# A change to a kernel

A Trainium2 kernel in raw Bass. Each change is traced through the code before it is run; then its result is given, and at the end why.

## The inputs

From the reference program:

~~~python
D_MODEL = 1024
BATCH = 1
SEQ = 1024
DEPTH = 1
CHUNK = 64
Q_BLOCK = 128
SB_HEAD_DIM = 64
SB_HEADS = (D_MODEL // 2) // SB_HEAD_DIM
SB_WIDTH = SB_HEADS * SB_HEAD_DIM
GLA_HEADS = 4
GLA_DV = (D_MODEL // 2) // GLA_HEADS
GLA_DK = GLA_DV // 2
GLA_VWIDTH = GLA_HEADS * GLA_DV
GLA_KWIDTH = GLA_HEADS * GLA_DK
GLA_GATE_RANK = 16
GLA_TAU = 16.0
MIX_WIDTH = SB_WIDTH + GLA_VWIDTH
D_FF = 2816
CONV_WIDTH = 3
N_MOD = 6
EPS = 1e-6
IN_SPLITS = (SB_WIDTH, SB_WIDTH, SB_WIDTH,
             GLA_KWIDTH, GLA_KWIDTH, GLA_VWIDTH,
             GLA_VWIDTH, GLA_GATE_RANK)
IN_WIDTH = sum(IN_SPLITS)
HEAD_DIM = 64
SWA_HEADS = 8
SWA_KV_HEADS = 2
SWA_WINDOW = 128
DSA_HEADS = 8
DSA_KV_RANK = 128
IDX_HEADS = 8
IDX_DIM = 64
IDX_TOPK_MAX = 256
DSA_QBLOCK = 128
REL_BUCKETS = 32
REL_MAX_DIST = 128
N_SELF_HEADS = SWA_HEADS + DSA_HEADS
MEM_LEN = 256
MEM_HEADS = 4
MEM_HEAD_DIM = D_MODEL // MEM_HEADS
D_FF_2 = 4 * D_MODEL
DN_ALPHA = (2.0 * DEPTH) ** 0.25
LN_EPS = 1e-5
def setup_inputs(seed=0):
    out = dict(first_inputs(seed))
    for name, value in second_inputs(seed + 1).items():
        if name != "x":
            out[name + "_2"] = value
    return out
def setup_inputs(seed=0):
    import zlib
    import numpy as np
    out = dict(_drawn_inputs(seed))
    spreads = {}
    factors = {'g_gla_out': 6.221,
     'g_norm2': 3.825,
     'b_conv': 7.446,
     'ln_emb_b_2': 4.741,
     'b_in_2': 8.0,
     'swa_sinks_2': 59.432,
     'dsa_kv_norm_g_2': 8.0,
     'idx_k_ln_g_2': 8.0,
     'idx_k_ln_b_2': 8.0,
     'b_o_2': 6.518,
     'ln1_b_2': 5.226,
     'xa_bq_2': 64.0,
     'xa_bkv_2': 8.0,
     'xa_bo_2': 6.676,
     'ln2_b_2': 5.478,
     'b_up_2': 8.0,
     'b_down_2': 8.0,
     'ln3_b_2': 5.589}
    for name, (base, spread) in spreads.items():
        noise = np.random.default_rng([zlib.crc32(name.encode()), seed]).standard_normal(out[name].shape)
        drawn = base * np.exp(spread * noise) if base else spread * noise
        out[name] = __import__('jax').numpy.asarray(drawn.astype(out[name].dtype))
    for name, factor in factors.items():
        out[name] = (out[name] * factor).astype(out[name].dtype)
    return out
~~~

## The kernel

This version passes the check below. Parts that the changes do not touch are left out, as marked.

~~~python
from contextlib import ExitStack
import numpy as np
import concourse.bass as bass
from concourse import mybir
from concourse.alu_op_type import AluOpType as ALU
F = mybir.dt.float32
R = mybir.dt.float32r
U32 = mybir.dt.uint32
I32 = mybir.dt.int32
BF = mybir.dt.bfloat16
ACT = mybir.ActivationFunctionType
AX = mybir.AxisListType.X
ds = bass.ds
P = 128
S = 1024
D = 1024
NT = S // P
KT = D // P
CW = 256
# ... lines 20 to 23 left out
SB_HEADS, HD = 8, 64
# ... lines 25 to 30 left out
SWA_HEADS, SWA_GROUP = 8, 4
DSA_HEADS, DC = 8, 128
TOPK = 256
BUCKETS, MAX_DIST = 32, 128
MEM, MEM_HEADS, MEM_HD = 256, 4, 256
# ... lines 36 to 41 stand in the diff
        self.named, self.used_sems = {}, []
        self.psum = ctx.enter_context(nc.psum_tensor("psum", [P, 8 * 512], F))
        self.bank = [self.psum[:, 512 * b:512 * b + 512] for b in range(8)]
        self.x = self.sb(ctx, "residual", [P, NT, D])
        self.x_at = nc.sbuf_base - 4 * NT * D
        self.ident = self.sb(ctx, "ident", [P, P])
        self.stats = self.sb(ctx, "x_stats", [P, NT, 12])
        self.w_raw_at = nc.sbuf_base
        self.w_raw = [self.sb(ctx, f"w_raw{s}", [P, KT * CW]) for s in range(2)]
        self.w_hl_at = nc.sbuf_base
        self.w_hl = [self.sb(ctx, f"w_hl{s}", [P, 2, KT * CW], R) for s in range(2)]
        self.w_hi, self.w_lo = ([w[:, part, :] for w in self.w_hl] for part in range(2))
        names = ("w_loaded", "w_hi_done", "w_ready", "lin_mm", "lin_evac", "lin_stored")
        self.wsem = {n: [self.sem(f"{n}{s}") for s in range(2)] for n in names}
        self.wbase = {n: [0, 0] for n in names}
        self.next_slot = 0
        self.used_sems = []
    def sb(self, ctx, name, shape, dt=F):
        self.named[name] = self.named.get(name, 0) + 1
        if self.named[name] > 1:
            name = f"{name}_{self.named[name]}"
        return ctx.enter_context(self.nc.sbuf_tensor(name, shape, dt))
    def over(self, name, shape, dt, offset):
        self.named[name] = self.named.get(name, 0) + 1
        return self.nc.alloc_sbuf_tensor_at(f"{name}_{self.named[name]}", shape, dt, offset=offset)
    def w_hl_offset(self, s, part, n):
        return self.w_hl_at + 4 * ((2 * s + part) * KT * CW + n)
    def sem(self, name):
        handle = self.nc.alloc_semaphore(name=name)
        self.used_sems.append(handle)
        return handle
# ... lines 73 to 83 left out
    def scratch(self, name, shape):
        return self.nc.dram_tensor(name, shape, F, kind="Internal").ap()
def rows(ap, n=P):
    return ap.rearrange("(a n) -> a n", a=1).broadcast_to([n, ap.shape[0]])
# ... lines 88 to 95 left out
def setup(k, band_rows):
    nc, d = k.nc, k.dram
    c = ExitStack()
    made, rel_in, rel_mm, rel_out = (k.sem(x) for x in ("ident_made", "rel_in", "rel_mm", "rel_out"))
    stored = k.sem("band_rows_stored")
# ... lines 101 to 132 left out
class ModulationRows:
    RING = 6
    def __init__(self, k, c, keep):
        d = self.d = k.dram
        self.k, self.n = k, 6 * KT
        self.acc = k.sb(keep, "ada_acc", [P, self.n])
        self.turned_rows = k.sb(keep, "ada_rows", [4 * KT, P])
        self.crow = k.sb(c, "ada_c", [P, D])
        self.ring = [k.sb(c, f"ada_w{s}", [P, D]) for s in range(self.RING)]
        self.bias = k.sb(c, "ada_b", [P, self.n])
        self.gains = k.sb(c, "ada_g", [P, 2 * KT])
        self.c_in, self.small_in, self.c_ready, self.one_added = (
            k.sem("ada_" + x) for x in ("c_in", "small_in", "c_ready", "one_added"))
        self.loaded = [k.sem(f"ada_loaded{s}") for s in range(self.RING)]
        self.prod, self.summed = k.sem("ada_prod"), k.sem("ada_summed")
# ... lines 148 to 151 left out
    def load(self, e, n):
        reached(e, self.summed, n - self.RING + 1)
        e.dma_start(self.ring[n % self.RING][:, :], self.d["w_ada"][n, :, :]).then_inc(self.loaded[n % self.RING], 16)
# ... lines 155 to 170 left out
        sem = lambda x: k.sem(f"n1_{x}")
        (aggr, aggregated, squared, ms_done, eps_made, std_done, rstd_done, normed, turned, copied, cols_done, hi, shifted, lo) = (
            sem(x) for x in ("aggr", "aggregated", "squared", "ms", "eps_made", "std", "rstd", "normed", "turned", "copied", "cols", "hi",
                             "shifted", "lo"))
# ... lines 175 to 178 left out
        std = k.sb(c, "n1_std", [P, NT])
        rstd = k.sb(c, "n1_rstd", [P, NT])
# ... lines 181 to 281 left out
class Linear:
    def __init__(self, k, w, n, kind, hh=None, hl=None, width=CW, tokens=S, banks=None, first_slot=None, halves_first=False):
        self.k, self.w, self.n, self.kind, self.hh, self.hl = k, w, n, kind, hh, hl
        self.width, self.tokens = width, tokens
        self.banks = (2 * tokens // S if tokens == S else 0) * 2 if kind == "T" else tokens // (2 * P)
        if tokens < S:
            self.banks = 1
        self.banks = banks or self.banks
        self.base = {name: list(v) for name, v in k.wbase.items()}
        self.early_done = {"load": 0, "hi": 0, "lo": 0}
        self.s0 = self.first_slot = k.next_slot if first_slot is None else first_slot
        k.next_slot = self.s0 ^ n % 2
        self.halves_first, self.begun = halves_first, {}
        self.uses = [0, 0]
        for s in range(2):
            uses = self.uses[s] = (n + 1 - (s ^ self.s0)) // 2
            for name, step in (("w_loaded", 16), ("w_hi_done", 1), ("w_ready", 1), ("lin_mm", self.banks),
                               ("lin_evac", self.banks)):
                k.wbase[name][s] += step * uses
# ... lines 301 to 315 left out
    def load(self, sp, c, i, s):
        if not self.own("load", c):
            return
        sp.wait_ge(*self.at("w_ready", s, i))
        sp.dma_start(self.k.w_raw[s][:, 0:KT * self.width], self.w[c, :, :]).then_inc(self.k.wsem["w_loaded"][s], 16)
# ... lines 321 to 344 left out
    def bank_products(self, pe, s, b):
        k, W, T = self.k, self.width, self.tokens
# ... lines 347 to 402 left out
class FirstStick:
    def __init__(self, k, at, qkT):
        self.qkT = qkT
        self.kk, self.k_hi, self.q_split, self.q = (
            k.over(f"stick_{n}", [P, S], R if n in ("k_hi", "q_split") else F, at + 4 * S * j)
            for j, n in enumerate(("k", "k_hi", "q_split", "q")))
        self.k_lo = k.over("stick_k_lo", [P, S], R, at)
        self.limit, self.unit = (k.over(f"stick_{n}", [P, P], BF, at + 16 * S + 2 * P * j)
                                 for j, n in enumerate(("limit", "unit")))
        self.loaded, self.his, self.los, self.made = (k.sem("stick_" + n) for n in ("loaded", "his", "los", "made"))
    def load(self, sp):
        for r in range(2):
            half = slice(r * HD, (r + 1) * HD)
            sp.dma_start(self.kk[half, :], self.qkT[SB_HEADS * HD:(SB_HEADS + 1) * HD, :]).then_inc(self.loaded, 16)
            sp.dma_start(self.q[half, :], self.qkT[0:HD, :]).then_inc(self.loaded, 16)
# ... lines 418 to 430 left out
    def split(self, pool):
# ... lines 432 to 436 left out
        pool.tensor_tensor(self.q_split[HD:P, :], self.q[HD:P, :], self.q_split[HD:P, :].bitcast(F),
# ... lines 438 to 448 stand in the diff
        if bias is not None:
            bt = k.sb(c, f"{name}_bias", [P, 2 * n] if kind == "T" else [P, n * width])
        with nc.Block() as block:
            @block.sync
            def _(sp):
                if bias is not None:
                    sp.dma_start(bt[:, :], bias if kind == "T" else rows(bias)).then_inc(bias_in, 16)
                if stick is not None:
# ... lines 457 to 463 stand in the diff
                        sp.dma_start(dst[:, ds(c * width, width)].rearrange("(i p) n -> p i n", p=P),
                                     stage[s][:, :].rearrange("p (i n) -> p i n", i=NT)).then_inc(stored[s], 16)
                pairs, s0 = n // 2, lin.s0
                if pairs:
# ... lines 468 to 473 left out
                            store(2 * i + s - 2, i - 1, s ^ s0)
# ... lines 475 to 480 stand in the diff
                    store(2 * pairs - 2 + s, pairs - 1, s ^ s0)
# ... lines 482 to 486 left out
                      .then_inc(mod_stored, 16)
# ... lines 488 to 494 stand in the diff
                if mods is None:
# ... lines 496 to 578 left out
def project_residual(k, name, lin, gate=None, bias=None, ahead=None):
# ... lines 580 to 630 left out
def residual_norm(k, name, src, lin, kind, gain, shift, hh, hl, ahead, gate=None, gate_row=None, bias=None, before=None, aside=None,
                  aside_done=None, y_at=None):
# ... lines 633 to 636 left out
        sem = lambda x: k.sem(f"{name}_{x}")
# ... lines 638 to 648 left out
        std = k.sb(c, f"{name}_std", [P, NT])
        rstd = k.sb(c, f"{name}_rstd", [P, NT])
# ... lines 651 to 656 left out
        first, last = lin.s0, (n - 1) % 2 ^ lin.s0
# ... lines 658 to 876 left out
    def __init__(self, k, name, uses, w_up, w_down):
        self.k, self.uses, self.first = k, uses, (w_up[0, :, :], w_up[1, :, :])
        self.first_slot, self.begun = 0, 0
        self.up_mm = k.nc.alloc_semaphore(name=f"up_mm_{name}")
        self.early_done = {"load": 0, "hi": 0, "lo": 0}
        self.base = {name: list(v) for name, v in k.wbase.items()}
        for s in range(2):
            k.wbase["w_loaded"][s] += 16 * uses[s]
            k.wbase["w_hi_done"][s] += uses[s]
            k.wbase["w_ready"][s] += uses[s]
# ... lines 887 to 901 left out
    def load(self, sp, s, use, src):
        if self.own("load", s, use):
            sp.wait_ge(*self.at("w_ready", s, use))
            sp.dma_start(self.k.w_raw[s][:, :], src).then_inc(self.k.wsem["w_loaded"][s], 16)
# ... lines 906 to 920 left out
        f, half = b % 2, b // 2
# ... lines 922 to 931 left out
    tile, half = out // 2, out % 2
# ... lines 933 to 946 left out
def ffn_conv(k, wt, w_up, w_down, conv, hh, hl, hh_at, hl_at, gate, low_at, lin, g_final, ln_gain, ln_shift, x_kept, a_kept):
    nc = k.nc
    G, PLAIN, H, PAD = NF1, 3, 512, 2
# ... lines 950 to 952 left out
        sem = lambda n: k.sem("ffn1_" + n)
# ... lines 954 to 959 left out
        std = k.sb(c, "ffn1_std", [P, NT])
        rstd = k.sb(c, "ffn1_rstd", [P, NT])
# ... lines 962 to 966 left out
        raw = k.over("ffn1_raw", [P, 2, PAD + S], F, t_at)
# ... lines 968 to 1011 left out
        tapped, partly, conved, silued, mult = (sem(n) for n in ("tapped", "partly", "conved", "silued", "mult"))
        stored = [sem(f"a_stored{s}") for s in range(2)]
# ... lines 1014 to 1548 left out
    G, PLAIN, H = F2C, 3, 512
# ... lines 1550 to 1552 left out
        sem = lambda n: k.sem("ffn2_" + n)
# ... lines 1554 to 1559 left out
        std = k.sb(c, "ffn2_std", [P, NT])
        rstd = k.sb(c, "ffn2_rstd", [P, NT])
        eps = k.sb(c, "ffn2_eps", [P, 1])
        X = [k.over(f"ffn2_x{j}", [P, 4, H], F, f_at + 8 * KB * j) for j in range(2)]
# ... lines 1564 to 1612 left out
        (bias_in, biased, scaled, x_saved, eps_made) = (
            sem(n) for n in ("bias_in", "biased", "scaled", "x_saved", "eps_made"))
# ... lines 1615 to 1624 left out
        rows_in, stats_done, aggr, std_done, gained, rstd_done, ready, stored = (
            sem(n) for n in ("rows_in", "stats", "aggr", "std", "gained", "rstd", "ready", "stored"))
# ... lines 1627 to 2147 left out
        for lag, stage in stages:
# ... lines 2149 to 2157 left out
        for lag, stage in stages:
# ... lines 2159 to 2162 left out
        for lag, stage in stages:
            if 0 <= m - lag < n:
                stage(m - lag)
def reached(e, sem, value):
    if not isinstance(value, int) or value > 0:
        e.wait_ge(sem, value)
def stick_breaking(k, qkT, v, mix, lin, lin_dst, mod_stored, first):
    nc = k.nc
    with ExitStack() as c:
        sem = lambda n: k.sem("sb_" + n)
        q = k.sb(c, "sb_q", [P, S])
        q_split = [first.q_split, k.sb(c, "sb_q_split1", [P, S], R)]
        at = nc.sbuf_base
# ... lines 2176 to 2178 left out
        LW = lin.width
# ... lines 2180 to 2185 left out
        stage = [k.over(f"sb_stage{s}", [P, NT // 2, LW], F, k.w_hl_offset(s, 1, KT * LW)) for s in range(2)]
        lin_stored = [sem(f"lin_stored{s}") for s in range(2)]
        hi_lo = sem("hi_lo")
        made = sem("limit_made")
        loaded = [sem(f"loaded{s}") for s in range(2)]
        v_in = [sem(f"v_in{s}") for s in range(2)]
        stored = [sem(f"stored{s}") for s in range(2)]
        z_done, rest_done, beta_done, scanned, w_done, turned, wT_done, pv, out, his, los = (
            sem(n) for n in ("z", "rest", "beta", "scanned", "w", "turned", "wT", "pv", "out", "his", "los"))
        N = SB_HEADS * NT
# ... lines 2196 to 2201 left out
                def load(h):
                    s = h % 2
                    reached(sp, out, NT * (h - 1))
                    for r in range(2):
                        sp.dma_start(kk[s][r * HD:(r + 1) * HD, :],
                                     qkT[(SB_HEADS + h) * HD:(SB_HEADS + h + 1) * HD, :]).then_inc(loaded[s], 16)
                    reached(sp, los, 2 * h - 3)
                    for r in range(2):
                        sp.dma_start(q[r * HD:(r + 1) * HD, :], qkT[h * HD:(h + 1) * HD, :]).then_inc(loaded[s], 16)
# ... lines 2211 to 2375 left out
def gla(k, gqT, pn, gf, w_fg, b_fg, g_out, mix, ahead=None):
# ... lines 2377 to 2380 left out
        sem = lambda n: k.sem("gla_" + n)
        qT = k.sb(c, "gla_qT", [P, 2, S])
# ... lines 2383 to 2406 left out
        stored = [sem(f"stored{s}") for s in range(2)]
# ... lines 2408 to 2591 left out
    return hot
# ... lines 2593 to 2599 stand in the diff
        H, QT = SWA_HEADS, NT // 2
        U = 2 * H
        p = [k.sb(c, f"swa_p{s}", [P, QT, 2 * P]) for s in range(2)]
        at = nc.sbuf_base
# ... lines 2604 to 2614 left out
        band, sink = [head.band, k.sb(c, "swa_band1", [P, 2 * P])], head.sink
# ... lines 2616 to 2625 left out
        q_in = [sem(f"q_in{s}") for s in range(2)]
        band_in = [sem(f"band_in{s}") for s in range(2)]
        stored = [sem(f"stored{s}") for s in range(2)]
# ... lines 2629 to 2636 left out
        with nc.Block() as block:
            @block.sync
            def _(sp):
                def load(h):
                    s = h % 2
                    reached(sp, q_split_done, h - 2)
                    if h > 1:
                        for r in range(2):
                            sp.dma_start(q[s][r * HD:(r + 1) * HD, :], qT[h * HD:(h + 1) * HD, :])\
                              .then_inc(q_in[s], 16)
                    reached(sp, logit, 5 * (h - 1))
                    sp.dma_start(band[s][:, :], bands(h)).then_inc(band_in[s], 16)
                load(1)
                sp.wait_ge(made, 1)
                for g in range(2):
                    sp.dma_start(vv[:, :, g, 0:HD], va[:, g * HD:(g + 1) * HD].rearrange("(i p) n -> p i n", p=P))\
                      .then_inc(v_in, 16)
                for r in range(2):
                    sp.dma_start(kk[1][r * HD:(r + 1) * HD, :], kT[HD:2 * HD, :]).then_inc(k_in, 16)
# ... lines 2656 to 2666 stand in the diff
                pool.memset(p[0][:, 0, 0:P], NEG).then_inc(made, 1)
                pool.memset(minus[:, :], NEG).then_inc(made, 1)
                def split_q(h):
                    s = h % 2
                    pool.wait_ge(q_rounded, h)
                    pool.tensor_tensor(q_split[s][HD:P, :], q[s][HD:P, :], q_split[s][HD:P, :].bitcast(F),
                                       ALU.subtract).then_inc(q_split_done, 1)
# ... lines 2674 to 2718 left out
            def _(act):
# ... lines 2720 to 2739 left out
                def mask(j):
# ... lines 2741 to 2756 left out
            def _(dve):
# ... lines 2758 to 2813 left out
                def output(u):
# ... lines 2815 to 2821 left out
                    if u % 2 == 0:
                        reached(dve, stored[h % 2], 16 * (h // 2))
                    dve.tensor_tensor(o[h % 2][:, QT * (u % 2):QT * (u % 2) + QT, :], vs(u)[:, :, 0:HD],
# ... lines 2825 to 2840 stand in the diff
        rms = k.sb(c, "idx_rms", [P, NT])
# ... lines 2842 to 2856 stand in the diff
        block_of = lambda first, i: k.bank[first + i // 4][:, (i % 4) * P:(i % 4 + 1) * P]
# ... lines 2858 to 2873 stand in the diff
                for i in range(NT):
                    mm = pe.transpose(block_of(0, i), raw[:, i * P:(i + 1) * P], k.ident[:, :])
                mm.then_inc(cb_turned, 1)
                pe.wait_ge(ik_steps, 2 * NT + 2)
                for i in range(NT):
                    mm = pe.transpose(block_of(4, i), twice[:, i, :, :].rearrange("p r d -> p (r d)"), k.ident[:, :])
                mm.then_inc(ikT_mm, 1)
# ... lines 2881 to 2884 left out
                def scores(n):
# ... lines 2886 to 2891 left out
                    if i == 0:
                        pe.wait_ge(q_lo, h + 1)
                    reached(pe, r_done, n - 3)
                    for a in range(0, L, 512):
                        b = min(L, a + 512)
                        for part in (ik_hi, ik_lo):
                            mm = pe.matmul(zs(n, a, b), q_split[h % 2][:, i * P:(i + 1) * P], part[:, a:b],
                                           start=part is ik_hi, stop=part is ik_lo)
                    mm.then_inc(z_done, 1)
# ... lines 2901 to 2910 stand in the diff
                act.wait_ge(cb_turned, 1)
                for i in range(NT):
                    reached(act, sq, i)
                    act.activation(junk[:, :], block_of(0, i), ACT.Square, scale=DC ** -0.5, accum_out=ms[:, i:i + 1])\
# ... lines 2915 to 2937 left out
            def _(pool):
                pool.memset(eps[:, :], LN_EPS).then_inc(eps_made, 1)
                for h in range(DSA_HEADS):
                    pool.wait_ge(q_hi, h + 1)
                    pool.tensor_tensor(q_split[h % 2][HD:P, :], q[h % 2][HD:P, :],
                                       q_split[h % 2][HD:P, :].bitcast(F), ALU.subtract).then_inc(q_lo, 1)
                pool.wait_ge(q_lo, DSA_HEADS)
                for i in range(NT):
                    blk = score[:, i, i * P:(i + 1) * P]
                    pool.wait_ge(added, N - NT + i + 1)
                    pool.affine_select(out=blk, in_=blk, compare_op=ALU.is_ge, fill=NEG, base=0,
                                       pattern=[[-1, P]], channel_multiplier=1).then_inc(masked, 1)
# ... lines 2950 to 2956 stand in the diff
                for i in range(NT):
                    dve.bn_aggr(mv[:, i, :], st[:, i, :]).then_inc(aggr, 1)
                dve.wait_ge(std, 1)
                dve.reciprocal(rstd[:, :], rstd[:, :]).then_inc(rstd_done, 1)
                dve.wait_ge(rstd_done, 1)
                for i in range(NT):
                    dve.tensor_scalar(ik[:, i, :], ik[:, i, :], mv[:, i, 0:1], rstd[:, i:i + 1],
                                      ALU.subtract, ALU.mult).then_inc(ik_steps, 1)
                dve.wait_ge(ik_steps, NT)
# ... lines 2966 to 2969 left out
                for r_ in range(2):
                    dve.tensor_tensor(twice[:, :, r_, :], ik[:, :, :],
                                      bi[:, :].rearrange("p (a d) -> p a d", a=1).broadcast_to([P, NT, HD]),
                                      ALU.add).then_inc(ik_steps, 1)
# ... lines 2974 to 2976 left out
                for i in range(NT):
                    dve.scalar_tensor_tensor(out=cn[:, i, :], in0=block_of(0, i), scalar=rms[:, i:i + 1], in1=gc[:, :],
                                             op0=ALU.mult, op1=ALU.mult).then_inc(cn_done, 1)
# ... lines 2980 to 2992 stand in the diff
                    else:
                        dve.wait_ge(added, n - NT + 1)
                        dve.scalar_tensor_tensor(out=score[:, i, 0:L], in0=r[n % 2][:, 0:L],
                                                 scalar=iw[:, i, h:h + 1], in1=score[:, i, 0:L],
# ... lines 2997 to 2999 left out
SELECTED = ON_DVE + ON_ACT
EARLY_TIES = 3
ALONE = TOPK // P
class FirstHead:
    def __init__(self, k, at, qT, kT, band, sinks):
        self.k, self.qT, self.kT, self.band_of, self.sinks = k, qT, kT, band, sinks
        names = ("k0", "k_hi0", "q0", "q_split0")
        self.kk, self.k_hi, self.q, self.q_split = (
            k.over("first_" + n, [P, S], R if n in ("k_hi0", "q_split0") else F, at + 4 * S * (j + 2))
            for j, n in enumerate(names))
        self.k_lo = k.over("first_k_lo0", [P, S], R, at + 8 * S)
        self.q_next = k.over("first_q1", [P, S], F, at + 40 * S)
        self.band = k.over("first_band0", [P, 2 * P], F, at + 44 * S)
        self.sink = k.over("first_sink", [P, SWA_HEADS], F, at + 45 * S)
    def load(self, sp, done):
        for r in range(2):
            half = slice(r * HD, (r + 1) * HD)
            sp.dma_start(self.kk[half, :], self.kT).then_inc(done, 16)
            sp.dma_start(self.q[half, :], self.qT[0:HD, :]).then_inc(done, 16)
            sp.dma_start(self.q_next[half, :], self.qT[HD:2 * HD, :]).then_inc(done, 16)
        sp.dma_start(self.band[:, :], self.band_of).then_inc(done, 16)
        sp.dma_start(self.sink[:, :], rows(self.sinks)).then_inc(done, 16)
def select_top(k, score, jobs, mem, b_v, hh, hl, kept, head, pick_at):
# ... lines 3023 to 3028 left out
    with ExitStack() as c:
        sem = lambda x: k.sem("top_" + x)
# ... lines 3031 to 3034 left out
        over = k.sb(c, "top_over", [P, na])
# ... lines 3036 to 3042 left out
        ahead = tuple(range(T0)) + tiles[0:EARLY_TIES]
        picks = [k.over(f"top_pick{m}", [P, (i + 1) * P], F, pick_at + 4 * P * sum(j + 1 for j in ahead[0:m]))
                 for m, i in enumerate(ahead)]
        stage = [k.sb(c, f"top_stage{j}", [P, S]) for j in range(2)]
        bq = k.sb(c, "top_bias_q", [P, 2 * lin_q.n])
        bk = k.sb(c, "top_bias_k", [P, 2 * lin_k.n])
        step, counted, thr_set, signed, chosen, masked = (
            sem(x) for x in ("step", "counted", "thr_set", "signed", "chosen", "masked"))
# ... lines 3051 to 3053 left out
        stored = [sem(f"stored{j}") for j in range(2)]
# ... lines 3055 to 3059 left out
        for lin in (lin_k, lin_v):
# ... lines 3061 to 3064 left out
        after = [(5 * (m + 1)) // 2 + 2 if m < 2 * lin_q.n else 26 + (3 * (m - 2 * lin_q.n)) // 2
                 for m in range(len(pieces))]
        with nc.Block() as block:
# ... lines 3068 to 3072 left out
                def load(m):
                    if m < len(steps):
                        lin, ch, i, sl = steps[m]
                        lin.load(sp, ch, i, sl)
# ... lines 3077 to 3207 left out
            def _(dve):
# ... lines 3209 to 3260 left out
                for t, i in enumerate(tiles[0:EARLY_TIES]):
# ... lines 3262 to 3270 left out
                                                     in1=same[:, 0:L], op0=ALU.is_le, op1=ALU.mult))
# ... lines 3272 to 3305 stand in the diff
        vs = lambda n, lo, hi: k.bank[6 + n % 2][:, lo:hi]
        key_bank = lambda half: k.bank[1 + 2 * half]
        col = lambda name, n: st[name][:, n:n + 1]
# ... lines 3309 to 3316 stand in the diff
                    for r in range(2):
# ... lines 3318 to 3326 stand in the diff
                        load(h + 2)
                    elif ahead and h + 2 == H:
                        ahead.early(sp, "load", 2)
                    sp.wait_ge(out, NT * (h + 1))
# ... lines 3331 to 3336 stand in the diff
                pool.memset(vv[:, :, :, HD:HD + 1], 1.0).then_inc(made, 1)
                for h in range(H):
                    s = h % 2
                    pool.wait_ge(k_rounded, h + 1)
                    if h:
                        pool.wait_ge(q_split_done, h)
                    pool.tensor_tensor(k_lo[s][:, :], kk[s][:, :], k_hi[s][:, :].bitcast(F), ALU.subtract)\
                        .then_inc(k_split, 1)
                    pool.wait_ge(q_rounded, h + 1)
# ... lines 3346 to 3437 left out
            def _(dve):
                for t in range(NT):
                    dve.wait_ge(v_mm, t + 1)
# ... lines 3441 to 3446 stand in the diff
                    near = 2 * P if i else P
                    f = L - near
                    w = p[n % NP]
                    if i == 0:
                        dve.wait_ge(band_in[h % 2], 16 * (h // 2 + 1))
                        dve.tensor_scalar(band[h % 2][:, :], band[h % 2][:, :], far[:, h:h + 1], None, ALU.subtract)\
                           .then_inc(band_done, 1)
                    dve.wait_ge(z_done, n + 1)
# ... lines 3455 to 3476 left out
def query_memory(k, lin, hh, hl, kT_dram, v_dram, bias, after):
    nc = k.nc
    KF, H = MEM_HD // P, MEM_HEADS
    N, STEPS = H * NT, H * NT // 2
    with ExitStack() as c:
        sem = lambda n: k.sem("xa_" + n)
        q = [k.sb(c, f"xa_q{s}", [P, KF, S]) for s in range(2)]
        kT = [k.sb(c, f"xa_kT{s}", [P, KF, MEM]) for s in range(2)]
# ... lines 3485 to 3491 left out
        bias_in, z_done, maxed, p_done, rden, p_scaled, turned, pT_done, pv, o_out, o_hi, o_lo, last_hi, last_lo = (
# ... lines 3493 to 3499 left out
        Z, T = k.bank[4 * (1 - s0)], k.bank[4 * (1 - s0) + 1]
# ... lines 3501 to 3504 left out
        with nc.Block() as block:
# ... lines 3506 to 3654 left out
            def _(dve):
# ... lines 3656 to 3674 left out
                def output(g):
                    h = g // 2
                    for f in range(KF):
# ... lines 3678 to 3680 left out
                        else:
                            dst = (slice(None), KF * h + f, half_of(g))
# ... lines 3683 to 3696 left out
def build(nc, d, out):
    with ExitStack() as ctx:
# ... lines 3699 to 3702 left out
        p2T = k.scratch("p2T", [1792, S])
        p2N = k.scratch("p2N", [S, 200])
        mkT = k.scratch("mkT", [D, MEM])
        mv = k.scratch("mv", [MEM, D])
        mix = k.scratch("mix", [S, D])
        bands = k.scratch("bands", [SWA_HEADS + DSA_HEADS, P, BAND])
# ... lines 3709 to 3714 left out
        with ExitStack() as c:
            with ExitStack() as c2:
# ... lines 3717 to 3725 left out
                with ExitStack() as c3:
# ... lines 3727 to 3730 left out
                    first = FirstStick(k, STICK_AT, p1T[0:1024, :])
# ... lines 3732 to 3739 left out
        with ExitStack() as c:
# ... lines 3741 to 3743 left out
            cn = k.over("latents", [P, NT, DC], F, low_at)
            cT = k.over("latentsT", [DC, S], F, low_at + 4 * NT * DC)
            score = k.over("index_score", [P, NT, S], F, low_at + 4 * NT * DC + 4 * S)
            kept = k.over("top_kept", [P, len(SELECTED)], U32, KEPT_AT)
            head_at = low_at + 4 * (NT * DC + S + NT * S)
            head = FirstHead(k, head_at, p2T[768:768 + 2 * HD, :], p2T[640:640 + HD, :], band_of(bands, 0), d["sinks"])
            with ExitStack() as c2:
# ... lines 3751 to 3756 left out
                lin_T1 = Linear(k, d["w_in2_T1"], 3, "T", hh, hl, first_slot=1, halves_first=True)
                lin_N = Linear(k, d["w_in2_N"], 1, "N", hh, hl, width=200)
                lin_T2 = Linear(k, d["w_in2_T2"], 4, "T", hh, hl)
                lin_mk, lin_mv = memory_linears(k, d["xa_wkv"])
                x_kept = k.scratch("x_kept", [P, NT * D])
# ... lines 3762 to 3785 stand in the diff
            hh, hl = halves(c)
            lin_o.hh = lin_q.hh = hh
            lin_o.hl = lin_q.hl = hl
            residual_norm(k, "out2", mix, lin_o, "ln", d["ln1_g"], d["ln1_b"], hh, hl, bias=d["b_o"],
# ... lines 3790 to 3799 left out
def chunked(w, width=CW):
# ... lines 3801 to 3806 left out
def laid_out(i):
# ... lines 3808 to 3812 left out
    qa, ka, va, qb, cb, iq, ik, iw = np.split(w2, cuts, axis=1)
# ... lines 3814 to 3843 left out
def kernel(**inputs):
# ... lines 3845 to 3848 left out
    dram = {name: nc.dram_tensor(f"in_{name}", a.shape, F, kind="ExternalInput").ap() for name, a in arrays.items()}
# ... lines 3850 to 3853 left out
~~~

## The check

Each version is built for the chip and then run in the instruction-level simulator with its race detector on. The run must end, and the outputs must be finite and agree with the reference within bounds. A version can fail by a data race, a semaphore race, a deadlock, NaN or inf, wrong values, a read of memory that it has not written, or a refusal by the build. The simulator fills memory that was never written with NaN and refuses most reads of bytes that still belong to an earlier tile. The race detector takes semaphore waits and drains, with what follows from them, as order. Queue order serves between TensorE's matmuls and transposes, except in the row-tile case below; on another engine it does not order a compute instruction's write after an earlier compute instruction's read, whatever the distance. It also counts as data races, when nothing orders them, two engines on one PSUM bank and 32-partition quadrant, reads included; two matmuls from different row tiles of one tiling mode into one bank and quadrant; and two Pool instructions in which different Q7 cores both read or both write the same 16 partitions, the cores being counted from each operand's start partition. A wait on an engine's compute instruction covers its earlier compute instructions. Most reads of SBUF or PSUM bytes last written under another tensor's name are refused, padding included.

## Change 1, to the kernel above

~~~diff
--- before.py
+++ after.py
@@ -36,6 +36,7 @@
 BAND = 384
 KEPT_AT = 229248
 STICK_AT = 211968
+SPARSE_AT = 217920
 class Kernel:
     def __init__(self, nc, ctx, dram):
         self.nc, self.ctx, self.dram = nc, ctx, dram
@@ -438,11 +439,11 @@
                            ALU.subtract).then_inc(self.los, 1)
         pool.wait_ge(self.los, 2)
 def project(k, name, lin, dst, bias=None, ahead=None, mods=None, turns=None, mod_rows=None, mod_stored=None,
-            stick=None, then=None):
+            stick=None, then=None, stays=None, stays_stored=None, loads=None):
     nc = k.nc
     n, kind, width = lin.n, lin.kind, lin.width
     with ExitStack() as c:
-        stage = [k.sb(c, f"{name}_stage{s}", [P, 8 * width]) for s in range(2)]
+        stage = [stays] * 2 if stays is not None else [k.sb(c, f"{name}_stage{s}", [P, 8 * width]) for s in range(2)]
         bias_in = k.sem(f"{name}_bias_in")
         stored = [k.sem(f"{name}_stored{s}") for s in range(2)]
         final, mod_mm, mod_out = (k.sem(f"{name}_{x}") for x in ("mod_final", "mod_mm", "mod_out"))
@@ -457,7 +458,11 @@
                     stick.load(sp)
                 def store(c, i, s):
                     sp.wait_ge(*lin.at("lin_evac", s, 4 * i + 4))
-                    if kind == "T":
+                    if stays is not None:
+                        sp.dma_start(dst[:, 0:2 * HD].rearrange("(i p) n -> p i n", p=P),
+                                     stays[:, :].rearrange("p (i n) -> p i n", i=NT)[:, :, 0:2 * HD])\
+                          .then_inc(stays_stored, 16)
+                    elif kind == "T":
                         sp.dma_start(dst[ds(c * CW, CW), :].rearrange("(f p) t -> p f t", p=P),
                                      stage[s][:, :].rearrange("p (f t) -> p f t", f=2)).then_inc(stored[s], 16)
                     else:
@@ -475,6 +480,8 @@
                     looped(sp, pairs - 1, ahead_by_two)
                 if n % 2:
                     lin.load(sp, n - 1, n // 2, s0)
+                if loads is not None:
+                    loads(sp)
                 if then is not None:
                     then.early(sp, "load", 2)
                 for s in range(2 if pairs else 0):
@@ -488,7 +495,7 @@
                 if n % 2:
                     store(n - 1, n // 2, s0)
                 for s in range(2):
-                    if lin.uses[s]:
+                    if lin.uses[s] and stays is None:
                         sp.wait_ge(stored[s], 16 * lin.uses[s])
             @block.scalar
             def _(act):
@@ -2593,7 +2600,7 @@
 def band_of(scratch, g):
     flat = scratch[g, :, :].rearrange("p y -> (p y)")
     return flat[P - 1:P - 1 + P * (BAND - 1)].rearrange("(p y) -> p y", y=BAND - 1)[:, 0:2 * P]
-def window_attention(k, qT, kT, va, bands, sinks, mix, head, score, kept):
+def window_attention(k, qT, kT, va, bands, sinks, mix, head, score, kept, then):
     nc = k.nc
     with ExitStack() as c:
         sem = lambda n: k.sem("swa_" + n)
@@ -2656,11 +2663,11 @@
                 for h in range(H):
                     if h + 2 < H:
                         load(h + 2)
+                    if h == 4:
+                        then.load(sp)
                     sp.wait_ge(out, 2 * (h + 1))
                     sp.dma_start(mix[:, h * HD:(h + 1) * HD].rearrange("(i p) d -> p i d", p=P),
                                  o[h % 2][:, :, :]).then_inc(stored[h % 2], 16)
-                for s in range(2):
-                    sp.wait_ge(stored[s], 16 * H // 2)
             @block.gpsimd
             def _(pool):
                 pool.memset(vv[:, :, :, :], 1.0).then_inc(made, 1)
@@ -2825,16 +2832,35 @@
                                       cols("rden", u).rearrange("p (i a) -> p i a", a=1).broadcast_to([P, QT, HD]),
                                       ALU.mult).then_inc(out, 1)
                 unrolled(U, [(0, logits), (2, output)])
-def index_scores(k, cbT, ik_dram, iw_dram, cn, cT, iqT, ik_hi, ik_lo, iw, score, ahead=None):
+    return stored
+class FirstIndex:
+    def __init__(self, k, c, cbT, iqT, score):
+        self.cbT, self.iqT, d = cbT, iqT, k.dram
+        self.d = d
+        self.p2n = score[:, 4:6, :].rearrange("p a n -> p (a n)")[:, 0:NT * 200]
+        self.raw = score[:, 7, :]
+        self.q = [k.sb(c, f"idx_q{s}", [P, S]) for s in range(2)]
+        self.latent_gain, self.key_gain, self.key_bias = (k.sb(c, "idx_" + n, [P, w]) for n, w in (("gc", DC), ("gi", HD), ("bi", HD)))
+        self.cb_in, self.gc_in, self.stored = (k.sem("idx_" + n) for n in ("cb_in", "gc_in", "p2n_stored"))
+        self.loaded = [k.sem(f"idx_loaded{s}") for s in range(2)]
+    def load_q(self, sp, h):
+        for half in range(2):
+            sp.dma_start(self.q[h % 2][half * HD:(half + 1) * HD, :], self.iqT[h * HD:(h + 1) * HD, :])\
+              .then_inc(self.loaded[h % 2], 16)
+    def load(self, sp):
+        sp.dma_start(self.raw, self.cbT).then_inc(self.cb_in, 16)
+        for row, name in ((self.key_gain, "ik_g"), (self.key_bias, "ik_b"), (self.latent_gain, "kv_g")):
+            sp.dma_start(row[:, :], rows(self.d[name])).then_inc(self.gc_in, 16)
+        self.load_q(sp, 0)
+        self.load_q(sp, 1)
+def index_scores(k, first, cn, cT, ik_hi, ik_lo, iw, score, ahead=None):
     nc, d = k.nc, k.dram
     with ExitStack() as c:
         sem = lambda n: k.sem("idx_" + n)
-        raw = k.over("idx_cbT", [P, S], F, k.w_hl_offset(0, 0, S))
+        raw, q, gc, gi, bi = first.raw, first.q, first.latent_gain, first.key_gain, first.key_bias
+        p2n = first.p2n.rearrange("p (i n) -> p i n", i=NT)
+        ik, iw_raw = p2n[:, :, 2 * HD:3 * HD], p2n[:, :, 3 * HD:3 * HD + DSA_HEADS]
         twice = k.over("idx_twice", [P, NT, 2, HD], F, k.w_hl_offset(1, 0, S))
-        ik = k.sb(c, "idx_ik", [P, NT, HD])
-        gc = k.sb(c, "idx_gc", [P, DC])
-        gi = k.sb(c, "idx_gi", [P, HD])
-        bi = k.sb(c, "idx_bi", [P, HD])
         junk = k.sb(c, "idx_junk", [P, DC])
         eps = k.sb(c, "idx_eps", [P, 1])
         ms = k.sb(c, "idx_ms", [P, NT])
@@ -2842,15 +2868,14 @@
         rstd = k.sb(c, "idx_rstd", [P, NT])
         st = k.sb(c, "idx_st", [P, NT, 6])
         mv = k.sb(c, "idx_mv", [P, NT, 2])
-        q = [k.sb(c, f"idx_q{s}", [P, S]) for s in range(2)]
         q_split = [k.w_hi[s][:, 0:S] for s in range(2)]
         r = [k.over(f"idx_r{s}", [P, S], F, k.w_hl_offset(s, 1, 0)) for s in range(2)]
-        ik_in, iw_in, cb_in, gc_in, eps_made, stats, aggr, std, rstd_done, ik_steps, iw_scaled, ikT_mm, ik_rounded, \
-            ik_split = (sem(n) for n in ("ik_in", "iw_in", "cb_in", "gc_in", "eps_made", "stats", "aggr", "std", "rstd",
+        cb_in, gc_in, loaded = first.cb_in, first.gc_in, first.loaded
+        eps_made, stats, aggr, std, rstd_done, ik_steps, iw_scaled, ikT_mm, ik_rounded, \
+            ik_split = (sem(n) for n in ("eps_made", "stats", "aggr", "std", "rstd",
                                          "ik_steps", "iw_scaled", "ikT_mm", "ik_rounded", "ik_split"))
         cb_turned, sq, rms_done, rms_inverse, cn_done, cT_mm, cT_done = (
             sem(n) for n in ("cb_turned", "sq", "rms", "rms_inverse", "cn", "cT_mm", "cT"))
-        loaded = [sem(f"loaded{s}") for s in range(2)]
         q_hi, q_lo, z_done, r_done, added, masked = (sem(n) for n in ("q_hi", "q_lo", "z", "relu", "added", "masked"))
         N = DSA_HEADS * NT
         zs = lambda n, lo, hi: k.psum[:, 1024 * (n % 4) + lo:1024 * (n % 4) + hi]
@@ -2858,16 +2883,12 @@
         with nc.Block() as block:
             @block.sync
             def _(sp):
-                sp.dma_start(ik[:, :, :], ik_dram.rearrange("(i p) n -> p i n", p=P)).then_inc(ik_in, 16)
-                for h in range(DSA_HEADS):
-                    reached(sp, q_lo, h - 1)
-                    for half in range(2):
-                        sp.dma_start(q[h % 2][half * HD:(half + 1) * HD, :], iqT[h * HD:(h + 1) * HD, :])\
-                          .then_inc(loaded[h % 2], 16)
-                    if h == 0:
-                        sp.dma_start(iw[:, :, :], iw_dram.rearrange("(i p) n -> p i n", p=P)).then_inc(iw_in, 16)
+                for h in range(2, DSA_HEADS):
+                    sp.wait_ge(q_lo, h - 1)
+                    first.load_q(sp, h)
                 if ahead:
                     ahead.early(sp, "load", 2)
+                sp.wait_ge(first.stored, 16)
             @block.tensor
             def _(pe):
                 pe.wait_ge(cb_in, 16)
@@ -2901,10 +2922,6 @@
                 unrolled(N, [(0, scores)])
             @block.scalar
             def _(act):
-                act.dma_start(raw[:, :], cbT).then_inc(cb_in, 16)
-                act.dma_start(gi[:, :], rows(d["ik_g"])).then_inc(gc_in, 16)
-                act.dma_start(bi[:, :], rows(d["ik_b"])).then_inc(gc_in, 16)
-                act.dma_start(gc[:, :], rows(d["kv_g"])).then_inc(gc_in, 16)
                 act.wait_ge(eps_made, 1)
                 act.wait_ge(aggr, NT)
                 act.activation(rstd[:, :], mv[:, :, 1], ACT.Sqrt, bias=eps[:, 0:1]).then_inc(std, 1)
@@ -2950,7 +2967,6 @@
                 pool.wait_ge(masked, NT)
             @block.vector
             def _(dve):
-                dve.wait_ge(ik_in, 16)
                 for i in range(NT):
                     dve.bn_stats(st[:, i, :], ik[:, i, :]).then_inc(stats, 1)
                 dve.wait_ge(stats, NT)
@@ -2980,13 +2996,14 @@
                 dve.wait_ge(ik_rounded, 1)
                 dve.tensor_tensor(ik_lo[:, :], k.psum[:, 2048:3072], ik_hi[:, :].bitcast(F), ALU.subtract)\
                    .then_inc(ik_split, 1)
-                dve.wait_ge(iw_in, 16)
-                dve.tensor_scalar(iw[:, :, :], iw[:, :, :], DSA_HEADS ** -0.5, None, ALU.mult).then_inc(iw_scaled, 1)
+                dve.tensor_scalar(iw[:, :, :], iw_raw, DSA_HEADS ** -0.5, None, ALU.mult).then_inc(iw_scaled, 1)
                 dve.wait_ge(iw_scaled, 1)
                 def add(n):
                     h, i = n // NT, n % NT
                     L = (i + 1) * P
                     dve.wait_ge(r_done, n + 1)
+                    if n == 4:
+                        dve.wait_ge(first.stored, 16)
                     if h == 0:
                         dve.tensor_scalar(score[:, i, 0:L], r[n % 2][:, 0:L], iw[:, i, h:h + 1], None, ALU.mult)\
                            .then_inc(added, 1)
@@ -3272,34 +3289,51 @@
                     choose(t, dve.tensor_tensor(picks[T0 + t][:, :], gt[:, 0:L], same[:, 0:L], ALU.add))
                     dve.wait_ge(chosen, T0 + t + 1)
                 dve.wait_ge(chosen, len(ahead))
-def sparse_attention(k, qbT, w_uk, w_uv, cT, mask, bands, rel_last, mix, ahead=None):
+class FirstSparse:
+    def __init__(self, k, at, qbT, w_uk, w_uv, band, rel_last):
+        self.sources = qbT, w_uk, w_uv, band, rel_last
+        self.q = k.over("dsa_q0", [P, S], F, at)
+        self.band = k.over("dsa_band0", [P, 2 * P], F, at + 4 * S)
+        self.uk = k.over("dsa_uk", [DC, DSA_HEADS, 2, HD], F, at + 5 * S)
+        self.uv = k.over("dsa_uv", [DC, DSA_HEADS, HD], F, at + 9 * S)
+        self.far = k.over("dsa_far", [P, DSA_HEADS], F, at + 11 * S)
+        self.q_in, self.band_in, self.uk_in, self.uv_in, self.far_in = (
+            k.sem("dsa_" + n) for n in ("q_in0", "band_in0", "uk_in", "uv_in", "far_in"))
+    def load(self, sp):
+        qbT, w_uk, w_uv, band, rel_last = self.sources
+        for r in range(2):
+            sp.dma_start(self.uk[:, :, r, :], w_uk.rearrange("h c d -> c h d")).then_inc(self.uk_in, 16)
+        for r in range(2):
+            sp.dma_start(self.q[r * HD:(r + 1) * HD, :], qbT[0:HD, :]).then_inc(self.q_in, 16)
+        sp.dma_start(self.band[:, :], band).then_inc(self.band_in, 16)
+        sp.dma_start(self.far[:, :], rows(rel_last)).then_inc(self.far_in, 16)
+        sp.dma_start(self.uv[:, :, :], w_uv.rearrange("h c d -> c h d")).then_inc(self.uv_in, 16)
+def sparse_attention(k, first, other_half, qbT, cT, mask, bands, mix, ahead=None):
     nc = k.nc
     with ExitStack() as c:
         sem = lambda n: k.sem("dsa_" + n)
         H = DSA_HEADS
         N = H * NT
-        q = [k.sb(c, f"dsa_q{s}", [P, S]) for s in range(2)]
+        q = [first.q, k.sb(c, "dsa_q1", [P, S])]
         q_split = [k.sb(c, f"dsa_q_split{s}", [P, S], R) for s in range(2)]
         at = nc.sbuf_base
         kk = [k.sb(c, f"dsa_k{s}", [P, S]) for s in range(2)]
         k_lo = [k.over(f"dsa_k_lo{s}", [P, S], R, at + 4 * S * s) for s in range(2)]
         k_hi = [k.sb(c, f"dsa_k_hi{s}", [P, S], R) for s in range(2)]
-        uk = k.sb(c, "dsa_uk", [DC, H, 2, HD])
-        uv = k.sb(c, "dsa_uv", [DC, H, HD])
+        uk, uv, far = first.uk, first.uv, first.far
         vv = k.sb(c, "dsa_v", [P, NT, H, HD + 1])
-        band = [k.sb(c, f"dsa_band{s}", [P, 2 * P]) for s in range(2)]
-        far = k.sb(c, "dsa_far", [P, H])
+        band = [first.band, k.sb(c, "dsa_band1", [P, 2 * P])]
         NP = 3
         p = [k.sb(c, f"dsa_p{s}", [P, S]) for s in range(NP)]
         pT_ = [k.sb(c, f"dsa_pT{s}", [P, NT, P]) for s in range(2)]
         st = {n: k.sb(c, "dsa_" + n, [P, N]) for n in ("shift", "rden")}
         o = [k.sb(c, f"dsa_o{s}", [P, NT, HD]) for s in range(2)]
-        q_in = [sem(f"q_in{s}") for s in range(2)]
-        band_in = [sem(f"band_in{s}") for s in range(2)]
+        q_in, band_in = [first.q_in, sem("q_in1")], [first.band_in, sem("band_in1")]
+        far_in, uk_in, uv_in = first.far_in, first.uk_in, first.uv_in
         stored = [sem(f"stored{s}") for s in range(2)]
-        (far_in, uk_in, uv_in, made, v_mm, v_done, k_mm, k_out, k_rounded, k_split, q_rounded, q_split_done, z_done,
+        (made, v_mm, v_done, k_mm, k_out, k_rounded, k_split, q_rounded, q_split_done, z_done,
          band_done, logit, biased, shifted, p_done, turned, pT_done, pv, rden, out) = (
-            sem(n) for n in ("far_in", "uk_in", "uv_in", "made", "v_mm", "v", "k_mm", "k_out", "k_rounded", "k_split",
+            sem(n) for n in ("made", "v_mm", "v", "k_mm", "k_out", "k_rounded", "k_split",
                              "q_rounded", "q_split", "z", "band", "logit", "biased", "shift", "p", "turned", "pT",
                              "pv", "rden", "out"))
         zs = lambda n, lo, hi: k.psum[:, 1024 * (n % 2) + lo:1024 * (n % 2) + hi]
@@ -3309,8 +3343,6 @@
         with nc.Block() as block:
             @block.sync
             def _(sp):
-                for r in range(2):
-                    sp.dma_start(uk[:, :, r, :], w_uk.rearrange("h c d -> c h d")).then_inc(uk_in, 16)
                 def load(h):
                     s = h % 2
                     reached(sp, q_split_done, h - 1)
@@ -3318,9 +3350,6 @@
                         sp.dma_start(q[s][r * HD:(r + 1) * HD, :], qbT[h * HD:(h + 1) * HD, :]).then_inc(q_in[s], 16)
                     reached(sp, biased, NT * (h - 1))
                     sp.dma_start(band[s][:, :], bands(h)).then_inc(band_in[s], 16)
-                load(0)
-                sp.dma_start(far[:, :], rows(rel_last)).then_inc(far_in, 16)
-                sp.dma_start(uv[:, :, :], w_uv.rearrange("h c d -> c h d")).then_inc(uv_in, 16)
                 load(1)
                 for h in range(H):
                     if h + 2 < H:
@@ -3331,6 +3360,7 @@
                     sp.dma_start(mix[:, h * HD:(h + 1) * HD].rearrange("(i p) d -> p i d", p=P), o[h % 2][:, :, :])\
                       .then_inc(stored[h % 2], 16)
                 for s in range(2):
+                    sp.wait_ge(other_half[s], 16 * SWA_HEADS // 2)
                     sp.wait_ge(stored[s], 16 * H // 2)
             @block.gpsimd
             def _(pool):
@@ -3441,6 +3471,8 @@
                     dve.tensor_copy(vv[:, t, :, 0:HD], k.bank[4 + t % 2][:, :].rearrange("p (h d) -> p h d", d=HD))\
                        .then_inc(v_done, 1)
                 dve.wait_ge(far_in, 16)
+                for s in range(2):
+                    dve.wait_ge(other_half[s], 16 * SWA_HEADS // 2)
                 def logits(n):
                     h, i = n // NT, n % NT
                     L = (i + 1) * P
@@ -3762,24 +3794,26 @@
                 ffn_conv(k, ffn, d["w_up"], d["w_down"], d["conv"], hh, hl, h_at, h_at + 4 * KT * S, mod2[3, :], low_at,
                          lin_T1, d["g_final"], d["ln_emb_g"], d["ln_emb_b"], x_kept, k.scratch("ffn1_a", [NF1, P, S]))
                 project(k, "in2T", lin_T1, p2T[0:768, :], bias=d["b_in2_T1"], ahead=lin_N)
-                project(k, "in2N", lin_N, p2N, bias=d["b_in2_N"])
                 k.free_sems()
                 with ExitStack() as c3:
+                    first = FirstIndex(k, c3, p2T[512:640, :], p2T[0:512, :], score)
+                    project(k, "in2N", lin_N, p2N, bias=d["b_in2_N"], stays=first.p2n, stays_stored=first.stored,
+                            loads=first.load)
                     ik_hi = k.sb(c3, "index_k_hi", [P, S], R)
                     ik_lo = k.sb(c3, "index_k_lo", [P, S], R)
                     iw = k.sb(c3, "index_w", [P, NT, DSA_HEADS])
-                    index_scores(k, p2T[512:640, :], p2N[:, 128:192], p2N[:, 192:200], cn, cT, p2T[0:512, :],
-                                 ik_hi, ik_lo, iw, score, ahead=lin_T2)
+                    index_scores(k, first, cn, cT, ik_hi, ik_lo, iw, score, ahead=lin_T2)
                 select_top(k, score, ((lin_T2, p2T[768:1792, :], d["b_in2_T2"]), (lin_mk, mkT, d["xa_bk"]),
                                       (lin_mv, mv, None)), d["memT"], d["xa_bv"], hh, hl,
                            kept, head, head_at + 24 * S)
             k.free_sems()
-            window_attention(k, p2T[768:1280, :], p2T[640:768, :], p2N[:, 0:128], lambda h: band_of(bands, h),
-                             d["sinks"], mix[:, 0:512], head, score, kept)
+            sparse = FirstSparse(k, SPARSE_AT, p2T[1280:1792, :], d["w_uk"], d["w_uv"], band_of(bands, SWA_HEADS), d["rel_last"])
+            swa_stored = window_attention(k, p2T[768:1280, :], p2T[640:768, :], p2N[:, 0:128], lambda h: band_of(bands, h),
+                                          d["sinks"], mix[:, 0:512], head, score, kept, sparse)
             lin_o = Linear(k, d["w_o"], D // CW, "N", first_slot=0)
             lin_q = Linear(k, d["xa_wq"], D // CW, "T", first_slot=0, halves_first=True)
-            sparse_attention(k, p2T[1280:1792, :], d["w_uk"], d["w_uv"], cT, score,
-                             lambda h: band_of(bands, SWA_HEADS + h), d["rel_last"], mix[:, 512:1024], ahead=lin_o)
+            sparse_attention(k, sparse, swa_stored, p2T[1280:1792, :], cT, score,
+                             lambda h: band_of(bands, SWA_HEADS + h), mix[:, 512:1024], ahead=lin_o)
         k.free_sems()
         with ExitStack() as c:
             h_at = nc.sbuf_base
~~~

### Trace

1. Inventory, in diff order.
- `SPARSE_AT = 217920`.
- `project` gains `stays`, `stays_stored`, `loads`. Its stage becomes the given view, its store copies columns 0:128, and its final wait on `stored` is skipped.
- `window_attention` calls `then.load(sp)` at h == 4, drops its end waits and returns `stored`.
- `FirstIndex` holds `p2n` (score rows 4 and 5), `raw` (score row 7), `idx_q`, gains and semaphores.
- `index_scores` reads `ik` and `iw_raw` from `p2n`, loads only q heads 2 to 7, and waits `first.stored` on SP and at n == 4 on DVE.
- `FirstSparse` places q0, band0, uk, uv and far at fixed bytes.
- `sparse_attention` drops those loads and waits `other_half` on SP and DVE.
- `build` moves `free_sems` ahead of in2N and wires the rest.

2. Stage shape. For `lin_N`, n = 1 and width = 200, so the old stage was 1600 columns. `p2n` is 2048 columns cut to `NT * 200` = 1600, the same shape. Token tile i sits at columns 200i to 200i+199. `ik` takes 128:192 and `iw_raw` takes 192:200, matching the old `p2N[:, 128:192]` and `p2N[:, 192:200]`. DRAM receives 0:128, the only columns that `va = p2N[:, 0:128]` reads. The evacuation lines are left out; nothing printed makes a view illegal there.

3. Who orders the evacuation before DVE reads `ik`, now that `ik_in` is gone? `store` runs on SP with `lin.at("lin_evac", s, 4)`, and `lin.banks` for kind N is 1024 // 256 = 4, so SP has seen all four evacuations before the block ends. The next block follows. The bytes are written and read under `index_score`. Closed, given that blocks are separated as every buffer reuse here requires.

4. Is `score` free while in2N runs? The c3 stack held ik_hi, ik_lo, iw, both q and the gains beside a live `score` before; it now holds the same less `idx_ik`, and in2N adds only an 800-byte-per-block bias in place of two stages. `cn` and `cT` are not touched by in2N, and the head area is not written by it. `cbT` and `iqT` come from `p2T[0:768]`; in2T's SP waits `stored[s]` for all uses before its block ends, and the same SP issues the new loads.

5. Is the in-flight p2N store raced by index_scores? It reads columns 0:128 of each 200. DVE's in-place normalisation writes 128:192, so they are disjoint. The first score write into rows 4 to 7 is h = 0, i = 4, at n == 4, preceded by `dve.wait_ge(first.stored, 16)`. Trips n = 0 to 3 write rows 0 to 3 only. Closed by that line.

6. Write after read by other accesses. Row 4 and 5 writes at n = 4, 5 follow reads of `ik` and `iw_raw`, and queue order on DVE is not enough. `iw_raw` is closed by `dve.wait_ge(iw_scaled, 1)`. The `twice` adds are the last `ik` reads: PE waits `ik_steps, 2 * NT + 2`, raises `ikT_mm`, and DVE waits `ik_rounded`, which is made from those transposes. Row 7 is `raw`, read by PE transposes before `cb_turned`; ACT waits `cb_turned` before its relu stream, and DVE at n = 7 waits `r_done, 8`. Closed.

7. Counters of the index loads. `loaded[0]` and `loaded[1]` receive 32 for heads 0 and 1, as before. Head 2 waits `q_lo, 1`, head 7 waits `q_lo, 6`, the old values. `gc_in` still totals 48 from three DMAs; the DVE line waiting for it is left out, though the total is unchanged. The new semaphores are created after the moved `free_sems`, and the weight semaphores are outside `used_sems`, so nothing in flight for `lin_N` is cleared.

8. p2N in DRAM: window_attention's SP reads `va`. `sp.wait_ge(first.stored, 16)` ends index_scores on SP and comes before the next `free_sems`. Closed.

9. Fixed bytes of FirstSparse, S = 1024: q0 at 217920 to 222016, band to 223040, uk (8·2·64·4 = 4096) to 227136, uv (2048) to 229184, far (32) to 229216. `KEPT_AT` is 229248, 32 bytes above. No overlap with kept.
Does it hit live window buffers? The old sparse stack was q 8192, q_split 8192, kk 8192, k_hi 8192, uk 4096, uv 2048, vv 16640, bands 2048, far 32, p 12288, pT 8192, st 512 (64·4·2), o 4096: 82720 bytes. With a base below or at 146656 (229376 minus that), head ends at base + 46112, about 192768 at most, if `head_at` is that base: the k0 offset of 8·S equals p0 and p1 (8192), which agrees. The new sparse stack is 71424 and ends by about 218080 at the bound; against 217920 the exact base is in left-out lines, and respecting kept gives base at most 146528, 32 bytes over in the extreme. The constant appears cut to fit, but this cannot be closed in print. The window's own tail after band1 is also unseen.

10. Sparse starts with heads 6 and 7 of `o` possibly still being stored. Early writers are SP (q1, band1), pool (`vv` memset), and k, q and v work: offsets 0 to 46336 (q1 4096, q_split to 12288, kk to 20480, k_hi to 28672, vv to 45312, band1 to 46336). The window's head area ends at 46112 and its band1 follows to 47136 if allocated at that point; `o`, allocated later, would lie above, over `p`, `pT`, `st` or `o`. Those are written only from `logits` on, and DVE waits `other_half[s], 64` before it: four stores per slot, 4·16. The exact place of `o` is left out.

11. Sparse semaphores. `q_in0` gets 32, `band_in0` 16, `uk_in` 32, `far_in` and `uv_in` 16 each, the old amounts. load(2) waits `q_split_done, 1` and `biased, 8`. No `free_sems` separates window and sparse. `qbT` rows were stored in select_top, in an earlier block. The mix consumers are covered by SP's waits on both `other_half` and `stored`. No cycle: the window stores depend on nothing in sparse.

12. Weighing: no printed line shows a fault. The riskiest new access is the score write at n = 4 over the staged projection, closed by `dve.wait_ge(first.stored, 16)` with `iw_scaled` and `ik_rounded`. The remaining exposure is the unseen placement of the window's `o` and the stack bases near 217920. The forecast is a pass, with a race as the alternative.

Verdict before the run: it passes the check (chance of passing: 77 in 100).

### Result

The version passed the check. It also gave the right result on a Trainium2 chip.

## Why change 1 passed

A near version failed with a data race:

~~~text
RaceCondition: Single-core race (core 0)
WRITE(dsa_shift) without proper synchronization with prior op READ(swa_o0) that updates swa_stored0 to 64, but this WRITE only waited on swa_stored0 >= 48 since its last clear or decrement (206 increments before that are not counted). The prior op is SDMA packets on HWDGE queue of SP (qSPDynamicHW) engines 0,1,2,3,4,5,6,7,8,9,10,11,12,13,14,15 (#362 on engine 0).
[cut]
~~~

From that version to this one:

~~~diff
--- before.py
+++ after.py
@@ -3472,4 +3472,6 @@
                        .then_inc(v_done, 1)
                 dve.wait_ge(far_in, 16)
+                for s in range(2):
+                    dve.wait_ge(other_half[s], 16 * SWA_HEADS // 2)
                 def logits(n):
                     h, i = n // NT, n % NT
~~~

The easiest break is the removed end of window_attention. Its SP no longer waits for the `o` stores, so the DMAs of heads 6 and 7 may still read the window's `o` buffers while sparse_attention reuses those bytes. Each slot stores four heads, 4 × 16 = 64.

The window's DVE had last waited `reached(dve, stored[h % 2], 16 * (h // 2))`. At h = 6 that is 48, the value in the near version's message. The message names the pair: the SP DMA's READ of `swa_o0`, which brings `swa_stored0` to 64, and the WRITE of `dsa_shift`.

Here DVE runs `dve.wait_ge(other_half[s], 16 * SWA_HEADS // 2)`, which is 64, for both slots before `logits`. The near version lacks only those lines. SP's same waits at the end of sparse_attention protect the later readers of `mix`, but come too late for this reuse.

The rule comes from the message: the overwrite needs a wait that reaches the store's completion. The DMA skill page agrees that only the full increment means a transfer is complete.

The staged projection in `score` is guarded separately by `dve.wait_ge(first.stored, 16)` at n == 4, with `iw_scaled`, `ik_rounded` and `r_done` covering the reads. Removing that wait was not run.

The trace in hindsight. The forecast was right. Step 10 decided it: it put the window's `o` over `p`, `pT`, `st` or `o` of the sparse stack and named the DVE wait for 64. The near message confirms one such overlap, `swa_o0` under `dsa_shift`.

The sums recount: 82720, 71424 and 218080 bytes, and 217952 against 217920 in the extreme case.

Step 9 rested on left-out stack bases and step 10 on the unprinted place of `o`. Steps 2 and 3 rested on unprinted evacuation lines. The pass settles for the simulator, and the right result on the chip supports, that `SPARSE_AT` is clear of live buffers. Step 12 ranked the `score` write as riskiest, while the near version's failure was at the `o` reuse of step 10.

To carry over. When a block's closing waits on its output stores are removed so that they overlap the next block, find every buffer of the next block that reuses the staging bytes, and check that its first writer is ordered, by its own wait or through another engine's, after the full final count, not only after the count of the last reuse inside the old block.
